# A change to a kernel

A Trainium2 kernel in raw Bass. Each change is traced through the code before it is run; then its result is given, and at the end why.

## The inputs

From the reference program:

~~~python
D_MODEL = 1024
BATCH = 1
SEQ = 256
DEPTH = 2
CTX_LEN = 256
GRID_W = 64
HALF_W = D_MODEL // 2
OUT_W = 2 * HALF_W
NA_HEADS = 8
NA_HD = HALF_W // NA_HEADS
NA_WIN_ROWS = 8
NA_WIN_COLS = 16
DN_HEADS = 4
DN_DK = HALF_W // DN_HEADS
DN_DV = DN_DK
WA_HEADS = 8
WA_KV_HEADS = 2
WA_GROUP = WA_HEADS // WA_KV_HEADS
WA_HD = HALF_W // WA_HEADS
WINDOW = 128
SSD_HEADS = 8
SSD_HD = HALF_W // SSD_HEADS
SSD_INNER = SSD_HEADS * SSD_HD
SSD_GROUPS = 2
SSD_STATE = 128
CHUNK = 64
CONV_K = 5
ROPE_BASE = 10000.0
EPS = 1e-6
NEG_INF = -1e30
FF_DENSE = 2816
N_EXPERTS = 8
TOP_K = 2
FF_EXPERT = 3584
N_EVEN = (DEPTH + 1) // 2
N_ODD = DEPTH // 2
EV_SIZES = (NA_HEADS * NA_HD, NA_HEADS * NA_HD, NA_HEADS * NA_HD, DN_HEADS * DN_DK, DN_HEADS * DN_DK, DN_HEADS * DN_DV, DN_HEADS * DN_DV, 4 * DN_HEADS)
EV_IN = sum(EV_SIZES)
OD_IN = sum(OD_SIZES)
kernel_name = 'hybrid_natten_deltanet_swa_ssd_moe_dit'
F32 = jnp.float32
~~~

The reference program's inputs, by name, type and shape:

~~~text
x: float32 [1, 256, 1024]
c: float32 [1, 1024]
ctx: float32 [1, 256, 1024]
c_ctx: float32 [1024]
ada_w: float32 [2, 1024, 6144]
ada_b: float32 [2, 6144]
norm_w: float32 [2, 4, 1024]
ev_w_in: float32 [1, 1024, 3600]
ev_w_out: float32 [1, 1024, 1024]
na_rpb: float32 [1, 8, 15, 31]
dn_conv: float32 [1, 5, 1536]
dn_a_log: float32 [1, 2, 4]
dn_dt_bias: float32 [1, 2, 4]
dn_norm: float32 [1, 128]
ffn_w1: float32 [1, 1024, 2816]
ffn_w3: float32 [1, 1024, 2816]
ffn_w2: float32 [1, 2816, 1024]
od_w_in: float32 [1, 1024, 2320]
od_w_out: float32 [1, 1024, 1024]
wa_sink: float32 [1, 8]
ssd_conv: float32 [1, 5, 1024]
ssd_a_log: float32 [1, 2, 8]
ssd_dt_bias: float32 [1, 2, 8]
ssd_d: float32 [1, 8]
ssd_norm: float32 [1, 512]
moe_router: float32 [1, 1024, 8]
moe_w1: float32 [1, 8, 1024, 3584]
moe_w3: float32 [1, 8, 1024, 3584]
moe_w2: float32 [1, 8, 3584, 1024]
~~~

## The kernel

This version passes the check below. Parts that the changes do not touch are left out, as marked.

~~~python
from contextlib import ExitStack
import concourse.bass as bass
from concourse import mybir
F32 = mybir.dt.float32
F32R = mybir.dt.float32r
U32 = mybir.dt.uint32
ALU = mybir.AluOpType
ACT = mybir.ActivationFunctionType
AX = mybir.AxisListType
P = 128
D = 1024
KD = D // P
LAT, CTX = 256, 256
T = 4
# ... lines 15 to 18 left out
E, FE = 8, 3584
EPS = 1e-6
TAPS = 5
# ... lines 22 to 30 left out
def build(nc, t, out):
    with ExitStack() as ctx:
# ... lines 33 to 35 left out
        def sb_split(name, width, shape=None, parts=None):
            at = (nc.sbuf_base + 31) // 32 * 32
# ... lines 38 to 42 left out
        def rounded(v):
            width, parts = twins[v.tensor.name]
            for a, b, twin in parts:
                if a <= v.offset < b:
                    return bass.AP(tensor=twin, offset=v.offset - a, ap=[[b - a, v.ap[0][1]]] + [list(x) for x in v.ap][1:])
        stage_sems = []
        def sem(name):
            s = nc.alloc_semaphore(name=name)
            stage_sems.append(s)
            return s
        bank = [ctx.enter_context(nc.psum_tensor(f"bank{i}", [P, 512], F32)) for i in range(8)]
        def quad(i):
            return bank[i][:, :].rearrange("p (a b) -> p a b", a=4)
        X = sb_split("residual", T * D, [P, T, D])
# ... lines 57 to 85 left out
            def link(ins):
                chain[key][1] += 1
                ins.then_inc(chain[key][0], 1)
                eng.wait_ge(chain[key][0], chain[key][1])
            return link
        def high(act, hi, v):
            return act.activation(rounded(hi), v, ACT.Copy)
        def low(dve, v, hi):
            return dve.tensor_tensor(rounded(v), v, rounded(hi).bitcast(F32), ALU.subtract)
# ... lines 95 to 235 left out
        def attention(tag, pairs, qT, kT_of, v_of, bias_of, sink_of, prob, probT, pool_beside, act_beside, act_after, dve_beside, bias_ready=None, pe_beside=None, sp_beside=None):
# ... lines 237 to 247 left out
            with nc.Block() as block:
# ... lines 249 to 256 left out
                def _(pe):
                    def scores(i):
                        tile, c = pairs[i]
                        lo = lo_of(i)
# ... lines 261 to 273 left out
                    def turn(i):
                        for part in range(2):
                            pe.wait_ge(s_n, 2 * i + part + 1)
                            if i:
                                pe.wait_ge(s_tc, 2 * (i - 1) + part + 1)
                            for b in range(lo_of(i) // P, 4):
                                mm = pe.transpose(bank[4 + part][:, b * P:b * P + P], prob[:, i % 2, part, b * P:b * P + P], ident)
                            mm.then_inc(s_t, 1)
# ... lines 282 to 335 left out
                def _(act):
                    def expo(i, part):
                        lo, bias = lo_of(i), column(nm, i, part)
# ... lines 339 to 345 left out
                    def copy_t(i, part):
                        lo = lo_of(i)
# ... lines 348 to 386 left out
        with nc.Block() as block:
# ... lines 388 to 453 left out
            def _(pe):
# ... lines 455 to 467 left out
                def turn(k):
                    for i in range(4):
                        if k == 0:
                            pe.wait_ge(s_xa, i // 2 + 1) if i % 2 == 0 else pe.wait_ge(s_xv, 1 + (i + 1) // 2)
                        mm = pe.transpose(bank[k][:, i * P:(i + 1) * P], xn0[:, i, k * P:(k + 1) * P], ident)
                    mm.then_inc(s_tp, 1)
# ... lines 474 to 608 left out
            def _(dve):
                def split(p):
# ... lines 611 to 614 left out
                    elif p == WCH:
                        for g in range(2):
                            hi = wgh[:, :, 32 * g:32 * g + 8]
# ... lines 618 to 750 left out
        def columns_and_turns(tag, n_raw, raw, cols_out, n_g, gs, gc, ngc, gl, ekd, exps, after, turned):
# ... lines 752 to 755 left out
            with nc.Block() as block:
                @block.tensor
                def _(pe):
# ... lines 759 to 762 left out
                    def turn(j):
                        if j >= 4:
                            pe.wait_ge((s_kva, s_kvv)[j % 2], (j - 4) // 2 + 1)
                        for b, src in enumerate(turned[j][0]):
                            mm = pe.transpose(bank[4 + j % 4][:, b * P:b * P + P], src, ident)
                        mm.then_inc(s_kv, 1)
# ... lines 769 to 814 left out
        with nc.Block() as block:
# ... lines 816 to 819 left out
            def _(pe):
# ... lines 821 to 824 left out
                def turn(j):
                    if j >= 4:
                        pe.wait_ge((s_kva, s_kvv)[j % 2], (j - 4) // 2 + 1)
                    for b, src in enumerate(dn_turned[j][0]):
                        mm = pe.transpose(bank[4 + j % 4][:, b * P:b * P + P], src, ident)
                    mm.then_inc(s_kv, 1)
# ... lines 831 to 911 left out
        with nc.Block() as block:
# ... lines 913 to 916 left out
            def _(pe):
# ... lines 918 to 945 left out
                def first(j):
# ... lines 947 to 1112 left out
        S, VN = cut(12288, 2, 512), cut(13312, 2, 512)
# ... lines 1114 to 1127 left out
        def token_tail(tag, l, which, gate_lat, gate_ctx, base, s_y):
            s_ss, s_r, s_stt, s_xa, s_sx, s_rx, s_xna, s_xnv, s_tp, s_ma, s_mv, s_hi, s_lo = (sem(f"{tag}_{x}") for x in
# ... lines 1130 to 1192 left out
            def turn(pe, i):
                pe.wait_ge(s_xna, i + 1)
                pe.wait_ge(s_xnv, i + 1)
                for k in range(KD):
                    pe.transpose(quad(2 * i + k // 4)[:, k % 4, :], xn[:, i % 2, k * P:k * P + P], ident).then_inc(s_tp, 1)
# ... lines 1198 to 1211 left out
        s_h1, s_h3, s_sl, s_g, s_13h, s_13l = (sem(f"ffn_{x}") for x in ("h1", "h3", "silu", "gated", "w13_high", "w13_low"))
        s_dn, s_dy, s_dh, s_dl = (sem(f"ffn_{x}") for x in ("down", "down_y", "down_high", "down_low"))
# ... lines 1214 to 1445 left out
        FS = cut(7232, 8, NTOK)
# ... lines 1447 to 1467 left out
        CONV_POOL, CONV_DVE = (0, 2, 4), (1, 3, 5, 6, 7)
# ... lines 1469 to 1476 left out
        with nc.Block() as block:
# ... lines 1478 to 1534 left out
            def _(pe):
# ... lines 1536 to 1542 left out
                def up(n, m, tok):
                    for k in range(KD):
                        w = (W13H[n % NS][:, m, k, :], W13[n % NS][:, m, k, :])
                        mm = split_matmul(pe, bank[4 * m + n % 2][:, tok], w, (hT[:, k, tok], catT[:, k, tok]), k == 0, k == KD - 1)
                    return mm
                def down(c, f, i, half):
                    x, o = tile_of[i], halves[half]
                    return split_matmul(pe, bank[2 * i + half][:, :], (gh(c)[:, f, x], GT[c][:, f, x]), (W2H[c % NS][:, f, o], W2[c % NS][:, f, o]),
                                        c == 0 and f == 0, c == NC - 1 and f == 1)
# ... lines 1552 to 1747 left out
            def _(dve):
# ... lines 1749 to 1757 left out
                def split_od(p):
                    if p < OCH:
                        dve.wait_ge(s_odh, p + 1)
                        n = slice(0, od_cols(p))
                        low(dve, WI[p % NOD][:, :, n], WIH[p % NOD][:, :, n]).then_inc(s_odl, 1)
# ... lines 1763 to 1775 left out
                for n in range(NF):
                    split_13(n + 2)
                    dve.wait_ge(s_sl, n + 1)
# ... lines 1779 to 1807 left out
                def rope(c):
                    src = rope_src(c)
# ... lines 1810 to 1813 left out
                    dve.tensor_tensor(src, rt[:, 0, :], rt[:, 1, :], ALU.add).then_inc(s_rd, 1)
                    dve.wait_ge(s_rd, c + 1)
                def convolve_channels(channels):
                    dve.wait_ge(s_csp, 1)
                    for c in channels:
                        dve.wait_ge(*od_copies(9 + c))
                        a, at_ = conv_halves(FS[:, c, :]), TAPS * CONV_DVE.index(c)
                        for k in range(TAPS):
                            if k == 0:
                                dve.tensor_scalar(a, CS[:, c, :, 0:256], SSDCONV(0, c), None, ALU.mult).then_inc(s_cd, 1)
                            else:
                                dve.wait_ge(s_cd, at_ + k)
# ... lines 1826 to 1874 left out
        s_h0, s_xs, s_st, s_hd, s_h, s_ld, s_lx, s_cb, s_mt, s_mu, s_yd, s_yo, s_yv, s_xd = (sem(f"ssd_{x}") for x in
# ... lines 1876 to 1884 left out
        def w1_high(act, k):
            act.wait_ge(s_wo1[k], 16)
            high(act, WO1H[k], WO1[k]).then_inc(s_w1h, 1)
        def w1_low(dve, k):
            dve.wait_ge(s_w1h, k + 1)
            low(dve, WO1[k], WO1H[k]).then_inc(s_w1l, 1)
        def cat1_low(dve, part):
            ks = slice(4 * part, 4 * part + 4)
            dve.wait_ge(s_c1h, part + 1)
            low(dve, catT[:, ks, lat1], hT[:, ks, lat1]).then_inc(s_c1l, 1)
        def ssd_pool(pool):
            pool.memset(H, 0.0).then_inc(s_h0, 1)
            pool.wait_ge(s_h0, 1)
            for n, (i, d, tile) in enumerate(ssd_steps):
                if n < 6:
                    if n >= 2:
                        pool.wait_ge(s_st, n - 1)
                    pool.tensor_tensor(heads(XS[:, n % 2, :], 8), heads(XT1[:, tile, :], 8), spread(hcol(DTD, tile, d), 8, HD), ALU.mult).then_inc(s_xs, 1)
# ... lines 1903 to 1907 left out
        def ssd_pe(pe):
            for n, (i, d, tile) in enumerate(ssd_steps):
# ... lines 1910 to 1938 left out
                if n < 6:
                    pe.wait_ge(s_xs, n + 1)
# ... lines 1941 to 1945 left out
        def ssd_act(act):
            high(act, hT[:, 0:4, lat1], catT[:, 0:4, lat1]).then_inc(s_c1h, 1)
# ... lines 1948 to 2013 left out
        def norm_act(act):
# ... lines 2015 to 2029 left out
            high(act, hT[:, 4:8, lat1], catT[:, 4:8, lat1]).then_inc(s_c1h, 1)
# ... lines 2031 to 2041 left out
        def out1_front(pe, i):
# ... lines 2043 to 2045 left out
            for k in range(4):
                pe.wait_ge(s_w1l, k + 1)
                for half in range(2):
                    o = slice(512 * half, 512 * half + 512)
                    split_matmul(pe, bank[2 * i + half][:, :], (hT[:, k, x], catT[:, k, x]), (WO1H[k][:, o], WO1[k][:, o]), k == 0, False)
        xn1, tmp1, ysq1 = cut(0, 2, D), cut(2048, D), cut(3072, 2, 512)
        wr = cut(28672, KD, E)
# ... lines 2053 to 2057 left out
        ixf, ee, tot = sm[:, 128:144], sm[:, 144:160], sm[:, 160:176]
        base, placed, rowf = sm[:, 176:192], sm[:, 192:224], sm[:, 224:228]
        most = sb("most_tokens", [1, 1], mybir.dt.int32)
# ... lines 2061 to 2068 stand in the diff
        rows_in = catT[:, 0:2, :].rearrange("p a b -> p (a b)")
        silu_h, prod, prodTh, prodTl = hT[:, 0:2, :], hT[:, 2:4, :], hT[:, 4:6, :], catT[:, 5:7, :]
# ... lines 2071 to 2077 left out
        early = [X[:, 2, :], X[:, 3, :], xn1[:, 0, :], xn1[:, 1, :]]
# ... lines 2079 to 2081 left out
        s_out = sem("result_stored")
        def at(e, times, add):
# ... lines 2084 to 2091 stand in the diff
            for e in range(E):
                body(e)
        def is_first(e):
            return e == 0
        def is_last(e):
            return e == E - 1
        def turns_before(e, add=0):
# ... lines 2099 to 2136 stand in the diff
            def turn_bank_free(pe, e, i):
                if not (is_first(e) and i < 0):
                    pe.wait_ge(s_mf, turns_before(e, i - 1))
                return turn_bank(e, i)
            def gather(pe, e, i, g):
                b = turn_bank_free(pe, e, i)
                for k in range(4):
                    kk = 4 * g + k
                    mm = pe.transpose(quad(b)[:, k, :], rows_in[:, kk * P:kk * P + P], ident)
                mm.then_inc(s_ms, 1)
            def gathered_high(act, e, i, g, q, modulated):
                act.wait_ge(s_ms, turns_before(e, i + 1))
                for k in range(4):
                    kk = 4 * g + k
                    ins = act.activation(xl[q][:, kk, :], quad(turn_bank(e, i))[:, k, :], ACT.Identity,
                                         bias=shift1[:, kk:kk + 1], scale=scale1[:, kk:kk + 1])
                ins.then_inc(s_vx, 1)
                act.wait_ge(s_vx, modulated + 1)
                act.activation(rounded(xh[q][:, 4 * g:4 * g + 4, :]), xl[q][:, 4 * g:4 * g + 4, :], ACT.Copy).then_inc(s_mh, 1)
            def gathered_low(dve, e, i, g, q):
                dve.wait_ge(s_mh, turns_before(e, i + 1))
                v = slice(4 * g, 4 * g + 4)
                low(dve, xl[q][:, v, :], xh[q][:, v, :]).then_inc(s_mf, 1)
            if r == 0:
# ... lines 2161 to 2169 left out
                halves = [slice(0, 512), slice(512, 1024)]
                tile_of = [slice(0, P), slice(P, 2 * P)]
                def front_sp(sp):
# ... lines 2173 to 2182 stand in the diff
                    out1_front(pe, 1)
                    norm_pe(pe)
                    pe.wait_ge(s_c1l, 2)
                    for i in range(2):
                        for half, o in enumerate(halves):
# ... lines 2188 to 2209 left out
                    pe.matmul(bank[1][:, 0:8], cst("before"), sel[:, 0:8], start=True, stop=True)
                    pe.matmul(bank[1][:, 8:16], cst("before"), sel[:, 8:16], start=True, stop=False)
# ... lines 2212 to 2215 left out
                    for g in range(2):
                        for k in range(4):
                            for i in range(2):
                                mm = pe.matmul(quad(turn_bank(0, g - 2))[:, k, :], xn1[:, i, (4 * g + k) * P:(4 * g + k + 1) * P], disp0[:, i, :], start=(i == 0), stop=(i == 1))
                        mm.then_inc(s_ms, 1)
# ... lines 2221 to 2227 stand in the diff
                        for half in range(2):
                            act.wait_ge(s_y, 2 * i + half + 1)
                            act.activation(ysq1[:, half, :], bank[2 * i + half][:, :], ACT.Square, accum_out=ss[:, 2 * i + half:2 * i + half + 1]).then_inc(s_ss, 1)
                    def normed(i):
                        for half, h in enumerate(halves):
                            act.wait_ge(s_xa, 2 * i + half + 1)
                            act.activation(G[:, i, h], X[:, i, h], ACT.Square, accum_out=ssx[:, 2 * i + half:2 * i + half + 1]).then_inc(s_sx, 1)
                        act.wait_ge(s_rx, i + 1)
                        act.activation(xn1[:, i, halves[0]], X[:, i, halves[0]], ACT.Copy, scale=rx[:, i:i + 1]).then_inc(s_xna, 1)
# ... lines 2237 to 2243 left out
                    squares(1)
# ... lines 2245 to 2251 stand in the diff
                        gathered_high(act, 0, g - 2, g, 0, g)
                def front_dve(dve):
# ... lines 2254 to 2260 stand in the diff
                            dve.wait_ge(s_xa, 2 * i)
                        for half, h in enumerate(halves):
                            dve.scalar_tensor_tensor(tmp1[:, h], bank[2 * i + half][:, :], rr[:, i:i + 1], G[:, 2, h], ALU.mult, ALU.mult).then_inc(s_stt, 1)
                        for half, h in enumerate(halves):
                            dve.wait_ge(s_stt, 2 * i + half + 1)
                            dve.tensor_tensor(X[:, i, h], X[:, i, h], tmp1[:, h], ALU.add).then_inc(s_xa, 1)
                        dve.wait_ge(s_rx, i + 1)
                        dve.tensor_scalar(xn1[:, i, halves[1]], X[:, i, halves[1]], rx[:, i:i + 1], None, ALU.mult).then_inc(s_xnv, 1)
                    def pick(i):
                        a, io = slice(8 * i, 8 * i + 8), cst("iota")[:, 0:8]
# ... lines 2271 to 2292 left out
                    link(dve.tensor_copy(pos, bank[1][:, 0:16]))
# ... lines 2294 to 2300 stand in the diff
                    link(dve.tensor_tensor(pos, pos, base, ALU.add))
                    every = lambda v, j: v.rearrange("p (i a e) -> p i a e", i=2, a=j)
# ... lines 2303 to 2309 stand in the diff
                    link(dve.reciprocal(ee[:, 4:6], ee[:, 2:4]))
# ... lines 2311 to 2360 left out
                out_bank = [[bank[1], bank[2]], [bank[3], bank[4]]]
                def last_pe_front(pe):
# ... lines 2363 to 2367 left out
                    for half, h in enumerate(halves):
                        pe.matmul(out_bank[0][half][:, :], ident, early[0][:, h], start=True, stop=False)
                def last_pe(pe):
                    pe.wait_ge(s_md, 1)
                    for i in range(2):
                        for half, h in enumerate(halves):
                            if i == 0:
# ... lines 2375 to 2381 stand in the diff
                        for half, h in enumerate(halves):
                            if i == 0:
                                act.wait_ge(s_d7, half + 1)
                                v = out_bank[0][half][:, :]
# ... lines 2386 to 2388 left out
                            act.activation(silu_h[:, half, :], v, ACT.Square, accum_out=fse[:, 2 * i + half:2 * i + half + 1]).then_inc(s_sq7, 1)
                            if half == 0 or i == 0:
                                act.wait_ge(s_sq7, 2 * i + half + 1)
                def last_pool(pool):
                    link = linker(pool, "pool")
                    for i in range(2):
                        pool.wait_ge(s_sq7, 2 * i + 2)
                        link(pool.tensor_tensor(rre[:, i:i + 1], fse[:, 2 * i:2 * i + 1], fse[:, 2 * i + 1:2 * i + 2], ALU.add))
# ... lines 2397 to 2403 stand in the diff
                        dve.wait_ge(s_sq7, half + 1)
                        dve.tensor_tensor(early[1][:, h], out_bank[0][half][:, :], G[:, 3, h], ALU.mult).then_inc(s_tg, 1)
                    dve.wait_ge(s_ea, 2)
                    for half, h in enumerate(halves):
                        dve.wait_ge(s_d7, half + 3)
                        dve.tensor_tensor(early[2][:, h], out_bank[1][half][:, :], early[2][:, h], ALU.add).then_inc(s_sum, 1)
                    for i in range(2):
                        if i == 1:
                            for half, h in enumerate(halves):
# ... lines 2413 to 2415 left out
                        for half, h in enumerate(halves):
                            dve.wait_ge(s_tg, 2 * i + half + 1)
                            dve.scalar_tensor_tensor(result[i][:, h], early[2 * i + 1][:, h], rre[:, i:i + 1], X[:, i, h], ALU.mult, ALU.add).then_inc(s_res, 1)
                def last_sp(sp):
                    for i in range(2):
                        for half, h in enumerate(halves):
                            sp.wait_ge(s_res, 2 * i + half + 1)
# ... lines 2423 to 2442 stand in the diff
                    fetch_rows(pool, 0)
                    pool.wait_ge(s_ms, 2)
            with nc.Block() as block:
# ... lines 2446 to 2480 stand in the diff
                        for j in range(4):
                            mm = pe.transpose(quad(b)[:, j, :], prod[:, (parity(e) + n) % 2, j * P:j * P + P], ident)
                        mm.then_inc(s_ms, 1)
                    def down(e, i, n):
                        c = n % NB
                        if c == 0 and not is_first(e):
# ... lines 2487 to 2495 stand in the diff
                                hi = rounded(prodTh[:, (parity(e) + n) % 2, x])
                                lo = rounded(prodTl[:, (parity(e) + n) % 2, x])
                                st, sp_ = c == 0 and jj == 0, c == NB - 1 and jj == 3
                                for half in range(2):
                                    o = slice(half * 512, half * 512 + 512)
# ... lines 2501 to 2530 stand in the diff
                    if r == 0:
                        last_pe_front(pe)
                    down(E - 1, NB, NB - 1)
# ... lines 2534 to 2536 left out
                def _(act):
# ... lines 2538 to 2578 stand in the diff
                        last_act(act)
                    else:
                        copy_y(E)
                @block.gpsimd
                def _(pool):
# ... lines 2584 to 2586 left out
                    if r == 0:
# ... lines 2588 to 2594 stand in the diff
                            pool.wait_ge(s_y7v, 1)
# ... lines 2596 to 2599 left out
                        if r == 0 and is_last(e):
# ... lines 2601 to 2603 left out
                        if r == 0 and e == E - 2:
                            early_rows(pool)
                @block.vector
                def _(dve):
                    def turned_low(e, i, n):
                        dve.wait_ge(s_mh, turns_before(e, i + 1))
# ... lines 2610 to 2641 stand in the diff
        full = nc.values_load(most[0:1, 0:1], engines=mybir.ALL_ENGINES, min_val=0, max_val=LAT)
        with nc.If(full > P):
# ... lines 2644 to 2647 left out
            with nc.Block() as block:
# ... lines 2649 to 2666 left out
                def _(dve):
# ... lines 2668 to 2671 left out
                    for i in range(2):
                        dve.wait_ge(s_fr, i + 1)
                        link(dve.scalar_tensor_tensor(xn1[:, i, :], ACC[:, i, :], fs[:, i:i + 1], G[:, 3, :], ALU.mult, ALU.mult))
                        dve.tensor_tensor(X[:, i, :], X[:, i, :], xn1[:, i, :], ALU.add).then_inc(s_fx, 1)
                @block.sync
                def _(sp):
                    sp.wait_ge(s_out, 64)
                    for i in range(2):
                        sp.wait_ge(s_fx, i + 1)
                        sp.dma_start(out.rearrange("(t p) d -> p t d", p=P)[:, i, :], X[:, i, :]).then_inc(s_out2, 16)
# ... lines 2682 to 2686 left out
def shape_constants():
# ... lines 2688 to 2706 left out
    for p in range(P):
        dd = p % 64
        at = (pos // 64 if dd < 32 else pos % 64).astype(np.float32)
# ... lines 2710 to 2752 left out
    for name, axis in (("od_w_in", 1), ("od_w_out", 0)):
# ... lines 2754 to 2764 left out
~~~

## The check

Each version is built for the chip and then run in the instruction-level simulator with its race detector on. The run must end, and the outputs must be finite and agree with the reference within bounds. A version can fail by a data race, a semaphore race, a deadlock, NaN or inf, wrong values, a read of memory that it has not written, or a refusal by the build. The simulator fills memory that was never written with NaN and refuses most reads of bytes that still belong to an earlier tile. The race detector takes semaphore waits and drains, with what follows from them, as order. Queue order serves between TensorE's matmuls and transposes, except in the row-tile case below; on another engine it does not order a compute instruction's write after an earlier compute instruction's read, whatever the distance. It also counts as data races, when nothing orders them, two engines on one PSUM bank and 32-partition quadrant, reads included; two matmuls from different row tiles of one tiling mode into one bank and quadrant; and two Pool instructions in which different Q7 cores both read or both write the same 16 partitions, the cores being counted from each operand's start partition. A wait on an engine's compute instruction covers its earlier compute instructions. Most reads of SBUF or PSUM bytes last written under another tensor's name are refused, padding included.

## Change 1, to the kernel above

~~~diff
--- before.py
+++ after.py
@@ -2061,8 +2061,30 @@
         NB = FE // 512
         RAW = [cut(4096 + s * 4096, 2048) for s in range(6)]
         HIGH = [cut(4096 + s * 4096 + 2048, 2048) for s in range(6)]
-        def half_view(v, kind):
-            return v.rearrange("p (k f) -> p k f", k=4) if kind < 2 else v.rearrange("p (j n) -> p j n", j=2)
+        NU, LEAD = 4, 3
+        def chunks_of(u):
+            return (2 * u, 2 * u + 1) if u < NU - 1 else (NB - 1,)
+        def ups_of(u):
+            return 4 if u < NU - 1 else 2
+        def unit_before(e, u):
+            return (e, u - 1) if u else (e - 1, NU - 1) if e else None
+        PIECES = []
+        up_at, down_at = {}, {}
+        for _e in range(E + 1):
+            for _u in range(NU if _e < E else 1):
+                if _e < E:
+                    for _kind in range(2):
+                        up_at[_kind, _e, _u] = len(PIECES)
+                        PIECES += [(_kind, _e, _u, p) for p in range(ups_of(_u))]
+                if unit_before(_e, _u):
+                    eb, ub = unit_before(_e, _u)
+                    for c in chunks_of(ub):
+                        down_at[NB * eb + c] = len(PIECES)
+                        PIECES += [(2, eb, c, h) for h in range(2)]
+        NPIECE = len(PIECES)
+        def piece_view(v, i):
+            kind, _, u, _ = PIECES[i]
+            return v.rearrange("p (k f) -> p k f", k=4 if kind < 2 and u == NU - 1 else 2)
         xh = [cut(2048 + q * 1024, KD, P) for q in range(2)]
         xl = [G[:, 4 + q, :].rearrange("p (k s) -> p k s", k=KD) for q in range(2)]
         disp0 = X[:, 2, 0:2 * P].rearrange("p (i s) -> p i s", i=2)
@@ -2084,8 +2106,6 @@
             return times * e + add
         def parity(e):
             return e % 2
-        def chunk_before(e, c):
-            return (e, c - 1) if c else (e - 1 if isinstance(e, int) else (e[0], e[1] - 1), NB - 1)
         def at_expert(v, e):
             return v[:, e:e + 1]
         def over_experts(eng, body):
@@ -2099,38 +2119,35 @@
             return 2 + add if is_first(e) else at(e, 9, add + 1)
         def turn_bank(e, i):
             return 4 + (i if is_first(e) else parity(e) + 1 + i) % 2
-        def gathers(c, last):
-            return [c - 4] if c in (4, 5) and not last else []
-        def slot(kind, e, n, h):
-            return h if kind == 2 and is_last(e) and n == NB - 1 else 2 * kind + h
         def experts(r):
             tag = f"moe{r}"
             s_w = [sem(f"{tag}_w_{i}") for i in range(6)]
-            s_hi = [sem(f"{tag}_high_{i}") for i in range(3)]
-            s_lo = [sem(f"{tag}_low_{i}") for i in range(3)]
-            s_used = [sem(f"{tag}_used_{i}") for i in range(3)]
+            s_hi, s_lo, s_used = (sem(f"{tag}_piece_{x}") for x in ("high", "low", "used"))
             s_sl, s_pr, s_ms, s_mh, s_mf, s_yc, s_ys, s_yfree, s_xs, s_vx = (sem(f"{tag}_{x}") for x in
                 ("silu", "gated", "turned", "turned_high", "turned_free", "y_copied", "y_stored", "y_free", "rows_in", "modulated"))
-            def load(sp, kind, e, c):
+            def load(sp, i):
+                kind, e, n, p = PIECES[i]
                 src = at_expert((w1e, w3e, w2e)[kind], e).rearrange("p a k f -> p (a k) f")
-                for h in range(2):
-                    part = src[:, 4 * h:4 * h + 4, c * 512:c * 512 + 512] if kind < 2 else src[:, 4 * c + 2 * h:4 * c + 2 * h + 2, :]
-                    s = slot(kind, e, c, h)
-                    if s != 2 * kind + h:
-                        sp.wait_ge(s_used[0], 2 * NB * E - 1 + h)
-                    elif NB * e + c:
-                        sp.wait_ge(s_used[kind], at(e, 2 * NB, 2 * c + h - 1))
-                    sp.dma_start(half_view(RAW[s], kind), part).then_inc(s_w[s], 16)
-            def high_weights(act, kind, e, n, halves_of=(0, 1)):
-                for h in halves_of:
-                    s = slot(kind, e, n, h)
-                    act.wait_ge(s_w[s], at(e, 16 * NB, 16 * (n + 1)) if s == 2 * kind + h else 16 * NB * E + 16)
-                    high(act, HIGH[s], RAW[s]).then_inc(s_hi[kind], 1)
-            def low_weights(dve, kind, e, n, halves_of=(0, 1)):
-                for h in halves_of:
-                    s = slot(kind, e, n, h)
-                    dve.wait_ge(s_hi[kind], at(e, 2 * NB, 2 * n + h + 1))
-                    low(dve, RAW[s], HIGH[s]).then_inc(s_lo[kind], 1)
+                if kind == 2:
+                    part = src[:, 4 * n + 2 * p:4 * n + 2 * p + 2, :]
+                elif n < NU - 1:
+                    part = src[:, 2 * p:2 * p + 2, 1024 * n:1024 * n + 1024]
+                else:
+                    part = src[:, 4 * p:4 * p + 4, 1024 * n:1024 * n + 512]
+                if i >= 6:
+                    sp.wait_ge(s_used, i - 5)
+                sp.dma_start(piece_view(RAW[i % 6], i), part).then_inc(s_w[i % 6], 16)
+            rounded_to, lowered_to = [0], [0]
+            def highs_to(act, n):
+                for i in range(rounded_to[0], min(n, NPIECE)):
+                    act.wait_ge(s_w[i % 6], 16 * (i // 6) + 16)
+                    high(act, HIGH[i % 6], RAW[i % 6]).then_inc(s_hi, 1)
+                    rounded_to[0] = i + 1
+            def lows_to(dve, n):
+                for i in range(lowered_to[0], min(n, NPIECE)):
+                    dve.wait_ge(s_hi, i + 1)
+                    low(dve, RAW[i % 6], HIGH[i % 6]).then_inc(s_lo, 1)
+                    lowered_to[0] = i + 1
             def fetch_rows(pool, e):
                 a = e * LAT + r * P
                 pool.dma_start(rows_in, expert_in[a:a + P, :]).then_inc(s_xs, 16)
@@ -2173,10 +2190,11 @@
                     ssd_sp(sp)
                     sp.wait_ge(s_yd, 8)
                     sp.dma_start(wr, t["moe_router"].rearrange("(k p) e -> p k e", p=P)).then_inc(s_wr, 16)
-                    load(sp, 0, 0, 0)
+                    load(sp, 0)
+                    load(sp, 1)
                     sp.wait_ge(s_y, 4)
-                    load(sp, 1, 0, 0)
-                    load(sp, 2, 0, 0)
+                    for i in range(2, 6):
+                        load(sp, i)
                 def front_pe(pe):
                     ssd_pe(pe)
                     out1_front(pe, 0)
@@ -2221,7 +2239,7 @@
                 def front_act(act):
                     ssd_act(act)
                     norm_act(act)
-                    high_weights(act, 0, 0, 0)
+                    highs_to(act, 2)
                     def squares(i):
                         if i:
                             act.wait_ge(s_ss, 2 * i)
@@ -2245,7 +2263,7 @@
                     modulate(0, range(KD))
                     normed(1)
                     modulate(1, range(4))
-                    high_weights(act, 1, 0, 0)
+                    highs_to(act, 4)
                     act.wait_ge(s_lv, 1)
                     act.activation(ee[:, 0:2], ee[:, 0:2], ACT.Exp).then_inc(s_e1, 1)
                     for g in range(2):
@@ -2254,7 +2272,7 @@
                     link = linker(dve, "dve")
                     ssd_dve(dve)
                     norm_dve(dve)
-                    low_weights(dve, 0, 0, 0)
+                    lows_to(dve, 2)
                     def add(i):
                         dve.wait_ge(s_r, i + 1)
                         if i:
@@ -2294,7 +2312,8 @@
                     for i in range(2):
                         ins = dve.tensor_scalar(disp0[:, i, :], cst("iota"), pos[:, 8 * i:8 * i + 1], sel[:, 8 * i:8 * i + 1], ALU.is_equal, ALU.mult)
                     ins.then_inc(s_dp, 1)
-                    low_weights(dve, 1, 0, 0)
+                    link(dve.tensor_reduce(tot[:, 0:1], bank[1][:, 16:24], AX.X, ALU.max))
+                    lows_to(dve, 4)
                     for g in range(2):
                         gathered_low(dve, 0, g - 2, g, 0)
                     dve.wait_ge(s_bs, 2)
@@ -2303,7 +2322,6 @@
                     link(dve.tensor_tensor(every(placed, 2), every(oh, 2), every(pos, 1).to_broadcast([P, 2, 2, 8]), ALU.mult))
                     link(dve.tensor_reduce(rowf, placed.rearrange("p (a e) -> p a e", e=8), AX.X, ALU.add))
                     dve.tensor_copy(row_of[:, :], rowf).then_inc(s_ix, 1)
-                    link(dve.tensor_reduce(tot[:, 0:1], bank[1][:, 16:24], AX.X, ALU.max))
                     dve.tensor_copy(most[:, :], tot[0:1, 0:1])
                     dve.wait_ge(s_e1, 1)
                     link(dve.tensor_scalar(ee[:, 2:4], ee[:, 0:2], 1.0, None, ALU.add))
@@ -2375,7 +2393,7 @@
                                 pe.wait_ge((s_y7a, s_y7v)[half], 1)
                             pe.matmul(out_bank[i][half][:, :], token_of[:, i, :], ysb[:, h], start=(i == 1), stop=True).then_inc(s_d7, 1)
                 def last_act(act):
-                    act.wait_ge(s_used[2], 2 * NB * E)
+                    act.wait_ge(s_used, NPIECE)
                     act.wait_ge(s_yfree, E)
                     act.activation(ysb[:, halves[0]], bank[6][:, :], ACT.Copy).then_inc(s_y7a, 1)
                     for i in range(2):
@@ -2397,7 +2415,7 @@
                         link(pool.tensor_scalar(rre[:, i:i + 1], rre[:, i:i + 1], 1.0 / D, EPS, ALU.mult, ALU.add))
                         pool.tensor_tensor(rre[:, i:i + 1], rre[:, i:i + 1], mhalf[:, 0:1], ALU.pow).then_inc(s_rr7, 1)
                 def last_dve(dve):
-                    dve.wait_ge(s_used[2], 2 * NB * E)
+                    dve.wait_ge(s_used, NPIECE)
                     dve.wait_ge(s_yfree, E)
                     dve.tensor_copy(ysb[:, halves[1]], bank[7][:, :]).then_inc(s_y7v, 1)
                     for half, h in enumerate(halves):
@@ -2423,20 +2441,18 @@
                             sp.dma_start(out.rearrange("(t p) d -> p t d", p=P)[:, i, h], result[i][:, h]).then_inc(s_out, 16)
             else:
                 def front_sp(sp):
-                    for kind in range(3):
-                        load(sp, kind, 0, 0)
+                    for i in range(6):
+                        load(sp, i)
                 def front_pe(pe):
                     pe.wait_ge(s_xs, 16)
                     for g in range(2):
                         gather(pe, 0, g - 2, g)
                 def front_act(act):
-                    high_weights(act, 0, 0, 0)
-                    high_weights(act, 1, 0, 0)
+                    highs_to(act, 4)
                     for g in range(2):
                         gathered_high(act, 0, g - 2, g, 0, g)
                 def front_dve(dve):
-                    low_weights(dve, 0, 0, 0)
-                    low_weights(dve, 1, 0, 0)
+                    lows_to(dve, 4)
                     for g in range(2):
                         gathered_low(dve, 0, g - 2, g, 0)
                 def front_pool(pool):
@@ -2446,35 +2462,27 @@
                 @block.sync
                 def _(sp):
                     front_sp(sp)
-                    def body(e):
-                        first = is_first(e)
-                        for c in range(1 if first else 0, NB):
-                            load(sp, 0, e, c)
-                            load(sp, 1, e, c)
-                            if c:
-                                if not (first and c == 1):
-                                    load(sp, 2, e, c - 1)
-                            else:
-                                load(sp, 2, e - 1, NB - 1)
-                    over_experts(sp, body)
-                    load(sp, 2, E - 1, NB - 1)
+                    for i in range(6, NPIECE):
+                        load(sp, i)
                     if r == 0:
                         last_sp(sp)
                 @block.tensor
                 def _(pe):
-                    def up(e, c, kind, out_bank):
-                        q = parity(e)
-                        for h in range(2):
-                            s = 2 * kind + h
-                            pe.wait_ge(s_lo[kind], at(e, 2 * NB, 2 * c + h + 1))
-                            wh, wl = rounded(half_view(HIGH[s], kind)), rounded(half_view(RAW[s], kind))
-                            for k in range(4):
-                                kk = 4 * h + k
+                    def up(e, u, kind):
+                        q, at_ = parity(e), up_at[kind, e, u]
+                        for i in range(at_, at_ + ups_of(u)):
+                            pe.wait_ge(s_lo, i + 1)
+                            wh, wl = rounded(piece_view(HIGH[i % 6], i)), rounded(piece_view(RAW[i % 6], i))
+                            rows_of = KD // ups_of(u)
+                            for k in range(rows_of):
+                                kk = rows_of * (i - at_) + k
                                 hi, lo = rounded(xh[q][:, kk, :]), rounded(xl[q][:, kk, :])
-                                pe.matmul(out_bank, hi, wh[:, k, :], start=(kk == 0), stop=False)
-                                pe.matmul(out_bank, hi, wl[:, k, :], start=False, stop=False)
-                                mm = pe.matmul(out_bank, lo, wh[:, k, :], start=False, stop=(kk == KD - 1))
-                            mm.then_inc(s_used[kind], 1)
+                                for n, c in enumerate(chunks_of(u)):
+                                    b, o = bank[2 * kind + (q + c) % 2][:, :], slice(512 * n, 512 * n + 512)
+                                    pe.matmul(b, hi, wh[:, k, o], start=(kk == 0), stop=False)
+                                    pe.matmul(b, hi, wl[:, k, o], start=False, stop=False)
+                                    mm = pe.matmul(b, lo, wh[:, k, o], start=False, stop=(kk == KD - 1))
+                            mm.then_inc(s_used, 1)
                     def turn(e, i, n):
                         b = turn_bank_free(pe, e, i)
                         pe.wait_ge(s_pr, at(e, NB, n + 1))
@@ -2487,9 +2495,9 @@
                             pe.wait_ge(s_yc, at(e, 1, 0))
                         pe.wait_ge(s_mf, turns_before(e, i + 1))
                         for h in range(2):
-                            pe.wait_ge(s_lo[2], at(e, 2 * NB, 2 * n + h + 1))
-                            s = slot(2, e, n, h)
-                            wh, wl = rounded(half_view(HIGH[s], 2)), rounded(half_view(RAW[s], 2))
+                            w = down_at[NB * e + n] + h
+                            pe.wait_ge(s_lo, w + 1)
+                            wh, wl = rounded(piece_view(HIGH[w % 6], w)), rounded(piece_view(RAW[w % 6], w))
                             for j in range(2):
                                 jj = 2 * h + j
                                 x = slice(jj * P, jj * P + P)
@@ -2501,30 +2509,32 @@
                                     pe.matmul(bank[6 + half][:, :], hi, wh[:, j, o], start=st, stop=False)
                                     pe.matmul(bank[6 + half][:, :], hi, wl[:, j, o], start=False, stop=False)
                                     mm = pe.matmul(bank[6 + half][:, :], lo, wh[:, j, o], start=False, stop=sp_)
-                            mm.then_inc(s_used[2], 1)
+                            mm.then_inc(s_used, 1)
                     def body(e):
-                        first, last = is_first(e), is_last(e)
                         i = 0
-                        pe.wait_ge(s_mf, 2 if first else turns_before(e, 0))
-                        for c in range(NB):
-                            lagged = not (first and c == 0)
-                            if not (first and c < 2):
-                                pe.wait_ge(s_sl, at(e, NB, c - 1))
-                            up(e, c, 0, bank[(parity(e) + c) % 2][:, :])
-                            if lagged:
-                                turn(e, i, c - 1)
+                        pe.wait_ge(s_mf, 2 if is_first(e) else turns_before(e, 0))
+                        for u in range(NU):
+                            before = unit_before(e, u)
+                            lagged = [c - NB * (before[0] != e) for c in chunks_of(before[1])] if before else []
+                            newest = NB * e + chunks_of(u)[-1]
+                            if newest >= 2:
+                                pe.wait_ge(s_sl, newest - 1)
+                            up(e, u, 0)
+                            i_turn = i
+                            for n in lagged:
+                                turn(e, i, n)
                                 i += 1
-                            if not (first and c < 2):
-                                pe.wait_ge(s_pr, at(e, NB, c - 1))
-                            up(e, c, 1, bank[2 + (parity(e) + c) % 2][:, :])
-                            i_turn = i - 1
-                            for g in gathers(c, last):
-                                if g == 0:
-                                    pe.wait_ge(s_xs, at(e, 16, 16 + 16 * r))
-                                gather(pe, e, i, g)
-                                i += 1
-                            if lagged:
-                                down(e, i_turn, c - 1)
+                            if newest >= 2:
+                                pe.wait_ge(s_pr, newest - 1)
+                            up(e, u, 1)
+                            if u == 2 and not is_last(e):
+                                pe.wait_ge(s_xs, at(e, 16, 16 + 16 * r))
+                                for g in range(2):
+                                    gather(pe, e, i, g)
+                                    i += 1
+                            for n in lagged:
+                                down(e, i_turn, n)
+                                i_turn += 1
                     front_pe(pe)
                     over_experts(pe, body)
                     turn(E - 1, NB, NB - 1)
@@ -2538,41 +2548,40 @@
                     def turned_high(e, i, n):
                         act.wait_ge(s_ms, turns_before(e, i + 1))
                         if NB * e + n >= 2:
-                            act.wait_ge(s_used[2], at(e, 2 * NB, 2 * n - 2))
+                            act.wait_ge(s_used, down_at[NB * e + n - 2] + 2)
                         act.activation(rounded(prodTh[:, (parity(e) + n) % 2, :]), bank[turn_bank(e, i)][:, :], ACT.Copy).then_inc(s_mh, 1)
                     def copy_y(e):
-                        act.wait_ge(s_used[2], at(e, 2 * NB, 0))
+                        act.wait_ge(s_used, down_at[NB * e - 1] + 2)
                         act.wait_ge(s_yfree, at(e, 1, 0))
                         for half in range(2):
                             ins = act.activation(ysb[:, half * 512:half * 512 + 512], bank[6 + half][:, :], ACT.Copy)
                         ins.then_inc(s_yc, 1)
                     def body(e):
-                        first, last = is_first(e), is_last(e)
                         i = 0
-                        for c in range(NB):
-                            if not (first and c == 0):
-                                eb, cb = chunk_before(e, c)
-                                high_weights(act, 2, eb, cb, (0,))
-                                turned_high(e, i, c - 1)
-                                high_weights(act, 2, eb, cb, (1,))
+                        for u in range(NU):
+                            before = unit_before(e, u)
+                            lagged = [c - NB * (before[0] != e) for c in chunks_of(before[1])] if before else []
+                            up3 = up_at[1, e, u]
+                            highs_to(act, up3 + LEAD)
+                            act.wait_ge(s_used, up3)
+                            for c in chunks_of(u):
+                                if NB * e + c >= 2:
+                                    act.wait_ge(s_pr, NB * e + c - 1)
+                                act.activation(silu_h[:, (parity(e) + c) % 2, :], bank[(parity(e) + c) % 2][:, :], ACT.Silu).then_inc(s_sl, 1)
+                            for n in lagged:
+                                turned_high(e, i, n)
                                 i += 1
-                            act.wait_ge(s_used[0], at(e, 2 * NB, 2 * c + 2))
-                            if not (first and c < 2):
-                                act.wait_ge(s_pr, at(e, NB, c - 1))
-                            act.activation(silu_h[:, (parity(e) + c) % 2, :], bank[(parity(e) + c) % 2][:, :], ACT.Silu).then_inc(s_sl, 1)
-                            if not (last and c == NB - 1):
-                                high_weights(act, 0, e, c + 1)
-                                high_weights(act, 1, e, c + 1)
-                            if c == 0 and not first:
+                            highs_to(act, up3 + ups_of(u) + LEAD)
+                            if u == 2 and not is_last(e):
+                                for g in range(2):
+                                    gathered_high(act, e, i, g, 1 - parity(e), at(e, 2, 2 + g))
+                                    i += 1
+                            highs_to(act, up3 + ups_of(u) + 2 * len(lagged) + LEAD)
+                            if u == 0 and e:
                                 copy_y(e)
-                            for g in gathers(c, last):
-                                gathered_high(act, e, i, g, 1 - parity(e), at(e, 2, 2 + g))
-                                i += 1
                     front_act(act)
                     over_experts(act, body)
-                    high_weights(act, 2, E - 1, NB - 1, (0,))
                     turned_high(E - 1, NB, NB - 1)
-                    high_weights(act, 2, E - 1, NB - 1, (1,))
                     if r == 0:
                         act.wait_ge(s_mt, 1)
                         act.activation(token_of, bank[0][:, 0:2 * P].rearrange("p (i s) -> p i s", i=2), ACT.Copy).then_inc(s_md, 1)
@@ -2588,7 +2597,7 @@
                         early_weights(pool)
                     for e in range(E):
                         if e + 2 < E:
-                            pool.wait_ge(s_ms, turns_before(e, NB if e == 0 else NB + 1))
+                            pool.wait_ge(s_ms, turns_before(e, NB - 1 if e == 0 else NB))
                             fetch_rows(pool, e + 2)
                         if r == 0 and is_last(e):
                             pool.wait_ge(s_y7a, 1)
@@ -2610,32 +2619,29 @@
                         x = (parity(e) + n) % 2
                         dve.tensor_tensor(rounded(prodTl[:, x, :]), bank[turn_bank(e, i)][:, :], rounded(prodTh[:, x, :]).bitcast(F32), ALU.subtract).then_inc(s_mf, 1)
                     def body(e):
-                        first, last = is_first(e), is_last(e)
                         i = 0
-                        for c in range(NB):
-                            if not (first and c == 0):
-                                eb, cb = chunk_before(e, c)
-                                low_weights(dve, 2, eb, cb, (0,))
-                                turned_low(e, i, c - 1)
-                                low_weights(dve, 2, eb, cb, (1,))
+                        for u in range(NU):
+                            before = unit_before(e, u)
+                            lagged = [c - NB * (before[0] != e) for c in chunks_of(before[1])] if before else []
+                            up3 = up_at[1, e, u]
+                            lows_to(dve, up3 + LEAD)
+                            for n in lagged:
+                                turned_low(e, i, n)
                                 i += 1
-                            more = not (last and c == NB - 1)
-                            if more:
-                                low_weights(dve, 0, e, c + 1)
-                            dve.wait_ge(s_sl, at(e, NB, c + 1))
-                            dve.wait_ge(s_used[1], at(e, 2 * NB, 2 * c + 2))
-                            x = (parity(e) + c) % 2
-                            dve.tensor_tensor(prod[:, x, :], silu_h[:, x, :], bank[2 + x][:, :], ALU.mult).then_inc(s_pr, 1)
-                            if more:
-                                low_weights(dve, 1, e, c + 1)
-                            for g in gathers(c, last):
-                                gathered_low(dve, e, i, g, 1 - parity(e))
-                                i += 1
+                            lows_to(dve, up3 + ups_of(u) + LEAD)
+                            dve.wait_ge(s_used, up3 + ups_of(u))
+                            for c in chunks_of(u):
+                                dve.wait_ge(s_sl, NB * e + c + 1)
+                                x = (parity(e) + c) % 2
+                                dve.tensor_tensor(prod[:, x, :], silu_h[:, x, :], bank[2 + x][:, :], ALU.mult).then_inc(s_pr, 1)
+                            if u == 2 and not is_last(e):
+                                for g in range(2):
+                                    gathered_low(dve, e, i, g, 1 - parity(e))
+                                    i += 1
                     front_dve(dve)
                     over_experts(dve, body)
-                    low_weights(dve, 2, E - 1, NB - 1, (0,))
+                    lows_to(dve, NPIECE)
                     turned_low(E - 1, NB, NB - 1)
-                    low_weights(dve, 2, E - 1, NB - 1, (1,))
                     if r == 0:
                         last_dve(dve)
         experts(0)
~~~

### Trace

1. Hunks in order.
- PIECES replaces half_view. It is one global order of weight pieces, with up_at, down_at and piece_view; NU=4, LEAD=3.
- chunk_before, gathers and slot go. s_hi, s_lo and s_used become single semaphores; load, highs_to and lows_to index RAW/HIGH by i % 6.
- Both fronts use the new calls. In front_dve the max of bank[1][:, 16:24] into tot moves up.
- last_act and last_dve wait s_used >= NPIECE.
- The sp body is a flat loop. PE up fills two banks per full unit (0/1 or 2/3), turns and gathers move, and down indexes by down_at.
- The ACT, pool and DVE bodies follow the units.

2. Do the piece numbers match use? Expert 0 gives:
- u0: 0-3, 4-7.
- u1: 8-11, 12-15, downs c0 16-17, c1 18-19.
- u2: 20-23, 24-27, downs 28-31.
- u3: 32-33, 34-35, downs 36-39.

Expert 1 u0 has 40-43, 44-47, then down c6 at 48-49. Expert 7 ends at 334, and the _e=8 pass adds 334-335, so NPIECE=336. PE consumes up 0, up 1, then the lagged downs, which is the same order, with one `then_inc(s_used, 1)` per piece. The final waits for 336 are met exactly.

3. Slots. `sp.wait_ge(s_used, i - 5)` for piece 6 needs count 1, so piece 0 is consumed. ACT then waits `16 * (i // 6) + 16` on s_w[i % 6]: piece 6 needs 32, piece 335 needs 16*56=896. One DMA is in flight per slot semaphore, since the next load needs the previous piece used. HIGH is rewritten only after that DMA, so after PE read it; DVE waits s_hi i+1 before writing RAW. Only ACT increments s_hi and only DVE s_lo, so no foreign increment can meet these waits.

4. Shapes. Full units view 2048 as [P,2,1024] and read rows 2p:2p+2, columns 1024n to 1024n+1024, at most 3072. Unit 3 views [P,4,512], columns 3072:3584. For kind 2, piece_view gives k=2, and rows reach 4*6+2+2=28=FE/P. In `wh[:, k, o]` unit 3 has only o=0:512. Every access stays inside.

5. PSUM reuse by up. For e0 u1, newest=3, so PE waits s_sl>=2 and s_pr>=2: both old banks have been read. For u3, newest=6 and the wait is 5, covering chunk 4, whose bank c=6 reuses. For e1 u0, newest=8 and the wait is 7, covering all of expert 0. Each bank gets its own start at kk=0, so the interleaved groups never share a zero region (the Trainium skill, PSUM page: start clears only its own bank × quadrants).

6. The first unit now writes banks 1 and 3 at once. Could it overtake the count reduction on bank 1? The reduction is linked in front_dve before gathered_low; PE waits s_mf>=2 before up, and both increments follow it. The old position, after gathered_low, would have exposed this; the new one closes it. The other side is whether columns 16:24 have been produced. The pos copy above it reads columns 0:16 of that bank after a hidden wait, and PE lines 2212-2215, which finish the 8:16 group, are left out. PE matmuls complete in order, so an increment on the last of them suffices; which instruction carries it is not printed. Nothing printed writes tot between the reduction and `tensor_copy(most...)`.

7. Turn counts. Expert 0: front 2, u1 2, u2 2 plus 2 gathers, u3 2, total 10 = turns_before(1,0). Later experts: 1+2+2+2+2=9, matching the factor 9. Expert 7 makes 7, and the final turn uses i=NB=7. Banks alternate: e0 i=7 gives bank 5, e1 i=0 gives 4; e1 i=8 gives 4, e2 i=0 gives 5. Turn i waits for s_mf through i-2.

8. Rows. Gathers in e0 are i=4,5, done at s_ms 8 = turns_before(0,6), which is NB-1. In e1 they are 5,6, so turns_before(1,7), NB. Pool refetches rows_in only after both.

9. SBUF double buffers. silu_h for chunk c waits s_pr NB*e+c-1, so chunk c-2 was multiplied. prod for c is written after s_used>=up3+ups; PE turned chunk c-2 before those ups, so the wait covers that read. prodTh for n waits down_at[n-2]+2, e.g. n=2 waits 18, after pieces 16-17. prodTl is written after s_mh, hence after the same wait. xl and xh for the next expert follow the gather, which follows every up that read that parity.

10. Deadlock in a middle unit, e0 u2 (up3=24). ACT highs_to(27): piece 26 needs used 21, so the first up-0 piece. PE reaches it after downs 16-19; the last of their highs came from the earlier highs_to(23), and piece 19's low heads DVE's lows_to(27). PE's s_sl>=4 came from u1. ACT then waits used 24, does the silus, and turned_high for turns 2 and 3, which PE made before up 1. highs_to(31): piece 30 needs used 25, in up 1. DVE lowers to 27, does turned_low, then lowers to 31, so up 1's last piece 27 is served. Gather i=4 waits s_mf 5, already given by turned_low(2); i=5 likewise waits 6. DVE's products need used 28 and the silus; used 28 comes before the gathers. ACT's highs_to(35): piece 34 needs used 29, the first down piece, whose low lies within 31. Piece 31's low comes in u3's first lows_to. No cycle.

11. The short unit and expert borders. u3: highs_to(37), piece 36 needs used 31, inside u2's downs, ready. e1 u0: highs_to(53), piece 52 needs used 47; DVE lowers to 51, covering down 48-49, so copy_y(1), waiting for 50, proceeds. Down c0 of e1 waits s_yc 1 in u1, later. copy_y reads banks 6/7 after those downs and before PE's next start there.

12. Ends. e7 u3: up3=328, and the third highs_to gives min(337,336). DVE lows_to(336) precedes the last turned_low; piece 335 loads after used 330. In the r=0 front, pieces 0,1 go to RAW[0..1] before s_y>=4, and 2-5 after it, the same regions as before. HIGH[4], HIGH[5] are now rounded earlier, yet only after a DMA that follows s_y>=4 on PE. The last down now uses slots 4,5; its s_used 336 gates the tail's ACT and DVE. Hidden lines that might use the removed names or regions are not printed.

13. Weighing: every printed count, bank and buffer closes, and the dependency chain has no cycle. The riskiest new access is the early read of bank[1][:, 16:24], closed against the later write by PE's wait for s_mf>=2; its producer side rests on left-out lines, a small remaining doubt. The forecast is a pass.

Verdict before the run: it passes the check (chance of passing: 84 in 100).

### Result

The version passed the check. It also gave the right result on a Trainium2 chip.

## Why change 1 passed

A near version failed with a data race:

~~~text
PsumBankConflict: PSUM bank conflict (core 0): DVE READ(bank1) and the earlier PE WRITE(bank1) both use PSUM bank 1, partitions 0-31, and nothing orders them: the earlier instruction is PE instruction #5108 and engine DVE is only synchronized with PE instructions through #5090.
Prior Instruction I-10487 :  PE Matmult out=[dt.float32@bank1_set:[[512, 128], [1, 512]]] in=[dt.float32r@arena_r8192_54_set+2560:[[8192, 128], [1, 512]], dt.float32r@gate_rows_r0_50_set+4352:[[6144, 128], [1, 128]]] start_tensor_calc=False stop_tensor_calc=False tile_size=(128, 128) tile_position=(0, 0) 
[cut]
~~~

From that version to this one:

~~~diff
--- before.py
+++ after.py
@@ -2313,4 +2313,5 @@
                         ins = dve.tensor_scalar(disp0[:, i, :], cst("iota"), pos[:, 8 * i:8 * i + 1], sel[:, 8 * i:8 * i + 1], ALU.is_equal, ALU.mult)
                     ins.then_inc(s_dp, 1)
+                    link(dve.tensor_reduce(tot[:, 0:1], bank[1][:, 16:24], AX.X, ALU.max))
                     lows_to(dve, 4)
                     for g in range(2):
@@ -2322,5 +2323,4 @@
                     link(dve.tensor_reduce(rowf, placed.rearrange("p (a e) -> p a e", e=8), AX.X, ALU.add))
                     dve.tensor_copy(row_of[:, :], rowf).then_inc(s_ix, 1)
-                    link(dve.tensor_reduce(tot[:, 0:1], bank[1][:, 16:24], AX.X, ALU.max))
                     dve.tensor_copy(most[:, :], tot[0:1, 0:1])
                     dve.wait_ge(s_e1, 1)
~~~

The case most likely to break is bank 1 in expert 0's first unit.

In the old order `up(0, 0, 0)` wrote only bank 0. Bank 1 waited for chunk 1, whose `s_lo[0]` target of 3 DVE reached only after `front_dve`, so after the reduction.

Now `chunks_of(0)` is (0, 1), and `up` writes banks 0 and 1 together, after `s_mf` 2, with each piece's matmuls waiting for `s_lo` of that piece only. The change moves `link(dve.tensor_reduce(tot[:, 0:1], bank[1][:, 16:24], AX.X, ALU.max))` ahead of `lows_to(dve, 4)` and `gathered_low`. Both `s_mf` increments therefore follow the linked read, and `pe.wait_ge(s_mf, 2 ...)` orders the write after it.

The near version differs only in leaving that reduction after them, so nothing made PE wait. Its message names a DVE read of bank 1 and a PE write of 512 columns. The operands fit piece 1: `xl[0]` at kk=2 (4096+256=4352) and `HIGH[1]` at `k` 0 and its second 512 columns (10240+512=10752, and 10752-8192=2560 if that arena part starts at 8192), so likely `up(0, 0, 0)` for chunk 1.

The rule is bank by quadrant, whatever the columns. It comes from the PSUM page of the Trainium skill and from the message.

The trace in hindsight. The forecast was right. Step 6 decided it: it found the first unit writing bank 1 beside the count reduction, and noted that the old position "would have exposed this", which the near version's run confirms. Two steps rested partly on left-out lines: step 6 for which wait covers the matmuls that produce columns 16:24, and step 12 for other users of the removed names and slot regions. The simulator pass settles both for the checker, and the correct chip result agrees. Step 6 did not name what protected bank 1 before the change, the `s_lo[0]` wait for chunk 1.

To carry over. When a reordering makes the first matmuls write more PSUM banks at once, find every earlier engine read of each added bank, at other columns too, and check that it precedes the increment those matmuls wait for.
